# A change to a kernel

A Trainium2 kernel in Tile. Each change is traced through the code before it is run; then its result is given, and at the end why.

## The inputs

From the reference program:

~~~python
D_MODEL = 1024
BATCH = 1
SEQ = 512
DEPTH = 1
CTX_LEN = 256
GRID_W = 64
MIX_W = D_MODEL
A_W = MIX_W // 2
A_GROUPS = 4
A_GROUP_DIM = A_W // A_GROUPS
A_CHUNK = 128
ROWS_PER_CHUNK = A_CHUNK // GRID_W
B_W = MIX_W - A_W
B_HEADS = 4
B_HEAD_DIM = B_W // B_HEADS
CONV_K = 3
GDN_CHUNK = 64
N_EXPERTS = 16
EC_CAPACITY = 2
EXPERT_FF = 1024
N_MOD = 6
NORM_EPS = 1e-6
COL_QKV = 3 * B_W
N_STATE_COLS = COL_QKV + 4 * B_HEADS
COL_Z_END = N_STATE_COLS + B_W
IN_COLS = COL_Z_END + 2 * A_W
DEPTH_2 = 2
N_EVEN = (DEPTH_2 + 1) // 2
N_ODD = DEPTH_2 // 2
GROUP_WIDTH = D_MODEL // 2
RET_HEADS = 4
RET_HEAD_DIM = GROUP_WIDTH // RET_HEADS
RET_W = RET_HEADS * RET_HEAD_DIM
RET_THETA = 10000.0
DIFF_HEADS = 4
DIFF_HEAD_DIM = GROUP_WIDTH // (2 * DIFF_HEADS)
DIFF_V_DIM = 2 * DIFF_HEAD_DIM
DIFF_QK_W = 2 * DIFF_HEADS * DIFF_HEAD_DIM
DIFF_V_W = DIFF_HEADS * DIFF_V_DIM
ROPE_THETA = 500000.0
DIFF_ROT_DIM = DIFF_HEAD_DIM // 4
MLA_HEADS = 4
MLA_Q_RANK = 256
MLA_KV_RANK = 128
def setup_inputs(seed=0):
    out = dict(first_inputs(seed))
    for name, value in second_inputs(seed + 1).items():
        if name != "x":
            out[name + "_2"] = value
    return out
def setup_inputs(seed=0):
    import zlib
    import numpy as np
    out = dict(_drawn_inputs(seed))
    spreads = {}
    factors = {'ctx': 3.898,
     'c_ctx': 6.684,
     'norm1_g': 2.727,
     'norm2_g': 4.051,
     'gdn_norm_g': 5.444,
     'gm_norm_g': 5.178,
     'gm_bs': 3.136,
     'b_router': 8.0,
     'ev_lq1_2': 199.0,
     'ev_lk1_2': 6.641,
     'ev_lq2_2': 46.136,
     'ev_lk2_2': 36.112,
     'ev_subln_2': 8.0,
     'od_q_norm_2': 21.59,
     'od_w_uq_2': 4.67,
     'od_kv_norm_2': 23.032,
     'od_gla_w2_f_2': 4.531,
     'od_gla_w2_b_2': 4.426,
     'od_gla_norm_2': 127.049,
     'moe_b_grp_2': 8.0,
     'moe_b_exp_2': 8.0}
    for name, (base, spread) in spreads.items():
        noise = np.random.default_rng([zlib.crc32(name.encode()), seed]).standard_normal(out[name].shape)
        drawn = base * np.exp(spread * noise) if base else spread * noise
        out[name] = jnp.asarray(drawn.astype(out[name].dtype))
    for name, factor in factors.items():
        out[name] = (out[name] * factor).astype(out[name].dtype)
    return out
~~~

## The kernel

This version passes the check below. Parts that the changes do not touch are left out, as marked.

~~~python
import math
from contextlib import ExitStack
import numpy as np
import concourse.bass as bass
import concourse.tile as tile
from concourse import mybir
F32 = mybir.dt.float32
F32R = mybir.dt.float32r
I32 = mybir.dt.int32
AF = mybir.ActivationFunctionType
OP = mybir.AluOpType
AX = mybir.AxisListType
PSUM = bass.MemoryType.PSUM
T = 512
D = 1024
NT = T // 128
KD = D // 128
# ... lines 18 to 20 left out
GRP = 4
# ... lines 22 to 58 left out
def bc(ap, n, at=-1):
    nd = len(ap.shape)
    pos = nd if at == -1 else at
    idx = tuple([slice(None)] * pos + [None] + [slice(None)] * (nd - pos))
    v = ap[idx]
    shape = list(v.shape)
    shape[pos] = n
    return v.to_broadcast(shape)
class Kernel:
    def __init__(self, tc, I, out, dbg=None):
        self.tc, self.nc, self.I, self.out, self.dbg = tc, tc.nc, I, out, dbg or {}
        self.es = ExitStack()
        self.wslot = 0
        self.waiting, self.share = [], 2
        self.order = list(range(NSLOT))
    def timed(self):
        return self.tc.block(schedule_with_timeline_sim=True)
    def setup(self):
        tc, nc = self.tc, self.nc
        self.cp = self.es.enter_context(tc.tile_pool(name="consts", bufs=1))
# ... lines 79 to 87 left out
        self.mod2 = self.cp.tile([128, 2, KD], F32, name="mod2")
        self.mhalf = self.cp.tile([128, 32], F32, name="mhalf")
        nc.gpsimd.memset(self.mhalf, -0.5)
        self.cols, rows = {}, [("final", "final_norm_g", None)] + \
            [(n, n + "_2", l) for n, l in (("ln1_g", 0), ("ln1_b", 0), ("ln2_g", 0), ("ln2_b", 0), ("ln1_g", 1), ("ln1_b", 1))]
        self.ncol = self.cp.tile([128, len(rows) * KD], F32, name="ncol")
        with tc.tile_pool(name="set", bufs=1) as sp, tc.tile_pool(name="setps", bufs=1, space=PSUM) as ps:
# ... lines 95 to 112 left out
    def load_w(self, src, n):
        kt = src.shape[0] // 128
        per = SLOT // n
        out = []
        for k0 in range(0, kt, per):
            m = min(per, kt - k0)
            t = self.slot()[:, :m * n].rearrange("p (k n) -> p k n", k=m)
            self.nc.sync.dma_start(t, src[k0 * 128:(k0 + m) * 128].rearrange("(k p) n -> p k n", p=128))
            out += [t[:, i, :] for i in range(m)]
        return out
# ... lines 123 to 132 left out
        self.work = [[f[:, i * D:(i + 1) * D] for i in range(2)] for f in flat]
    def open_moe(self, rowscale=None):
# ... lines 135 to 143 left out
        self.gs = mp.tile([128, 4], F32, name="gs")
# ... lines 145 to 153 left out
        V = self.nc.vector
        for k in range(NT):
            V.tensor_tensor(self.S[g % 2][:, k].rearrange("p (e s) -> p e s", e=GRP), bc(self.c("slots"), GRP, 1),
                            bc(self.pos[:, k, g * GRP:(g + 1) * GRP], 64), OP.is_equal)
# ... lines 158 to 215 left out
        py = self.mps.tile([128, 512], F32, name="py", bufs=1)
# ... lines 217 to 247 left out
        V = self.nc.vector
# ... lines 249 to 252 left out
        V, A = nc.vector, nc.scalar
        V.tensor_tensor(self.Sx, bc(self.c("slots")[:, :32], NT, 1), bc(self.posx, 32), OP.is_equal)
# ... lines 255 to 299 left out
        py = self.mps.tile([128, 512], F32, name="pg", bufs=2)
# ... lines 301 to 313 left out
    def moe_loop(self, E, load, after, nb=None, rows=()):
# ... lines 315 to 318 left out
        tiles = [(tt, n) for tt in range(NT) for n in range(2)]
        def step(e, W, more=False, then=None):
            g, j, half = e // GRP, e % GRP, e % 2
# ... lines 322 to 363 left out
        for e in range(E):
            W = Ws[e % depth]
# ... lines 366 to 374 left out
            with tc.If(v > 0) as some:
# ... lines 376 to 381 left out
                with several.Else():
                    step(e, W, True, following)
            with some.Else():
                step(e, W, False, following)
        for tt, n in tiles:
# ... lines 387 to 406 left out
    def project_out(self, ps, tag, bufs, tt, lhs, W):
        for n in range(2):
            p = ps.tile([128, 512], F32, name=tag, bufs=bufs)
            for k in range(KD):
                self.nc.tensor.matmul(p, lhs(tt, k), W[k][:, n * 512:(n + 1) * 512], start=(k == 0), stop=(k == KD - 1))
            x = self.X[:, tt, n * 512:(n + 1) * 512]
            self.nc.vector.tensor_tensor(x, x, p, OP.add)
    def residual(self, rows, eng):
        g, b = self.affine
        for t, r in zip(rows, (g, b)):
            if r is not None:
                self.bcast_into(t, r)
                self.nc.scalar.activation(t, t, AF.Copy, scale=ALPHA)
        for tt in range(NT):
            x = self.X[:, tt]
            eng.tensor_tensor(x, x, rows[0], OP.mult)
            if b is not None:
# ... lines 424 to 430 left out
    def tokens2(self, l, ps, lhs, W):
        nc, tc, I = self.nc, self.tc, self.I
        self.open_tokens(512)
        mp = self.mp
        V, A = nc.vector, nc.scalar
        gcol, bcol = self.cols["ln1_g", l], self.cols["ln1_b", l]
# ... lines 437 to 444 left out
        wb = self.work[0][1][:, :KD * 36].rearrange("p (k n) -> p k n", k=KD)
# ... lines 446 to 453 left out
        for tt in range(NT):
            self.project_out(ps, "S", 4, tt, lhs, W)
            x = self.X[:, tt]
            self.layer_norm(x, x, mp)
            xt = self.work[1][tt % 2].rearrange("p (a b) -> p a b", a=KD)
            for hk in range(2):
                p = ps.tile([128, 512], F32, name="tr", bufs=2)
                for kk in range(4):
                    k = hk * 4 + kk
                    nc.tensor.transpose(p[:, kk * 128:(kk + 1) * 128], x[:, k * 128:(k + 1) * 128], self.c("ident"))
# ... lines 464 to 470 left out
    def router2(self, l):
        nc, tc, I = self.nc, self.tc, self.I
        self.open_moe()
        mp, mps = self.mp, self.mps
        E = 32
        V, A = nc.vector, nc.scalar
        lg = self.lg
        sm = lambda name, *s: mp.tile([128, NT] + list(s), F32, name=name)
        G = lg[:, :, 0:4]
# ... lines 480 to 497 left out
        V.tensor_scalar(M, rep, BIG, None, op0=OP.is_ge)
# ... lines 499 to 523 left out
        nbf = self.work[1][0][0:1, :E * 14].rearrange("p (e b) -> p e b", b=14)
        V.tensor_scalar(nbc, pc[0:1, 0:E], 1.0 / 32, -2.0, op0=OP.mult, op1=OP.add)
        V.tensor_tensor(nbf, bc(nbc, 14), bc(self.c("slots")[0:1, 0:14], E, 1), OP.is_gt)
# ... lines 527 to 529 left out
    def moe2(self, l):
        nc, I = self.nc, self.I
        def load(e):
            return (self.load_w(I["moe_w_gate_2"][l, e], 512), self.load_w(I["moe_w_up_2"][l, e], 512),
                    self.load_w(I["moe_w_down_2"][l, e], 1024))
        self.residual(self.work[1], nc.gpsimd)
        last = l == 1
        self.affine = (I["ln2_g_2"][l], I["ln2_b_2"][l])
        self.norm_cols = (self.cols["ln2_g", 0], self.cols["ln2_b", 0])
# ... lines 539 to 548 left out
    def late(self, pool, *names):
        out = []
        for n in names:
# ... lines 552 to 555 left out
            out.append(t)
# ... lines 557 to 559 left out
    def set_order(self, order):
        self.order, self.wslot = list(order), 0
# ... lines 562 to 567 left out
    def stream(self, pool, loads):
        self.loads, self.parts, self.split_pool = list(loads), [], pool
    def parts_ahead(self, count):
        while len(self.parts) < count and self.loads:
            load, n = self.loads[0]
            if not isinstance(load, list):
                load = load()
            w, rest = load[0], load[1:]
            self.loads[:1] = [(rest, n)] if rest else []
            self.parts.append(self.split_w(self.split_pool, w, n))
    def proj(self, banks, ah, al, token_major, ctx=None):
        nc = self.nc
        for k in range(KD):
            self.parts_ahead(3)
            wh, wl = self.parts.pop(0)
            for m in range(len(banks)):
                c = slice(m * 128, (m + 1) * 128)
# ... lines 585 to 593 left out
            self.fill(self.share)
    def fill(self, share):
        while share > 0 and self.waiting:
            n, f = self.waiting.pop(0)
            f()
            share -= n
    def mixer1(self):
        nc, tc, I = self.nc, self.tc, self.I
        V, A, G = nc.vector, nc.scalar, nc.gpsimd
        R = self.R
# ... lines 604 to 610 left out
        qT = R(8, 0, 2048).rearrange("p (h t) -> p h t", h=4)
# ... lines 612 to 617 left out
        self.m1 = m1 = {"uT": uT, "ybT": R(7, 0, 2048).rearrange("p (t h j) -> p t h j", t=4, h=4),
                        "gt1": R(5, 0, 1024), "gt2": R(5, 1024, 512)}
        self.set_order(range(8))
# ... lines 621 to 623 left out
        pp = e2.enter_context(tc.tile_pool(name="m1p", bufs=1))
        ps = e2.enter_context(tc.tile_pool(name="m1ps", bufs=1, space=PSUM))
# ... lines 626 to 636 left out
        lmod = lambda j: self.load_w(I["w_mod"][0, :, j * 512:(j + 1) * 512], 512)
        lkey = lambda r: self.load_w(I["w_in"][0, r * 512:r * 512 + 512, 512:1024], 512)
        wmod = {j: lmod(j) for j in (0, 2)}
# ... lines 640 to 648 left out
        turn = [0]
        def ptr(names=("tr",)):
            turn[0] += 1
            return ps.tile([128, 512], F32, name=names[turn[0] % len(names)], bufs=1)
# ... lines 653 to 656 left out
        cols = mp.tile([128, 100], F32, name="cols")
        A.activation(cols, p[:, :100], AF.Copy)
        scT = mp.tile([128, KD, 32], F32, name="scT")
        G.memset(scT, 0.0)
        for j in range(2):
            A.activation(scT[:, :, j], cols[:, 8 * j:8 * j + 8], AF.Silu)
        cw = cols[:, 40:76]
# ... lines 664 to 667 left out
        for i in (2, 3, 4, 5, 0, 1):
# ... lines 669 to 675 left out
            for hk in range(2):
                p = ptr(PJ)
                for kk in range(4):
                    k = hk * 4 + kk
                    nc.tensor.transpose(p[:, kk * 128:(kk + 1) * 128], xn[:, k * 128:(k + 1) * 128], ident)
# ... lines 681 to 686 left out
        def mod_cols(ps, pool, tag, j, W, out, bias):
            ms = self.mod_chunk(ps, pool, W, tag)
            p = ps.tile([128, 512], F32, **tag)
            for d in range(4):
                nc.tensor.matmul(p[:, 2 * d:2 * d + 2], ms[:, d * 128:(d + 1) * 128], self.c("sel2")[:, 0:2], start=(d == 0),
                                 stop=(d == 3), skip_group_check=True)
            n = out.shape[2]
            V.tensor_tensor(out, p[:, 0:8].rearrange("p (d j) -> p d j", j=2)[:, :, 0:n], bc(bias, n), OP.add)
        def inputs(i):
            for j in (i, 2 + i):
                mod_cols(ps, pp, {"name": "tr", "bufs": 1}, j, wmod[j], modc[:, 4 * j:4 * j + 4], cols[:, 24 + 4 * j:28 + 4 * j])
            sc = modc[:, 8 + 4 * i:12 + 4 * i]
            V.scalar_tensor_tensor(sc, sc, 1.0, bc(cols[:, 16 + 4 * i:20 + 4 * i], 2), op0=OP.add, op1=OP.mult)
# ... lines 700 to 705 left out
        wmod.update((j, lmod(j)) for j in (1, 3))
        Wk += lkey(1)
        self.set_order([2, 3, 0, 1])
        m6 = lambda n, *s: mp.tile([128, 6] + list(s), F32, name=n)
        Gc, neG, egl, ew, ct = m6("Gc", 8), m6("neG", 8), m6("egl", 8), m6("ew", 8), m6("ct", 8)
# ... lines 711 to 716 left out
        half = mp.tile([128, 32], F32, name="half")
        G.memset(half, 0.5)
# ... lines 719 to 735 left out
        win = lambda c0, n=512: self.load_w(I["w_in"][0, :, c0:c0 + n], n)
# ... lines 737 to 739 left out
        hd = lambda m: slice(m * 128, (m + 1) * 128)
        def after_ab():
# ... lines 742 to 760 left out
            V.tensor_tensor(ew, pG[:, 48:96].rearrange("p (t u) -> p t u", u=8), Gc, OP.subtract)
            A.activation(egl, pG[:, 48:96].rearrange("p (t u) -> p t u", u=8), AF.Exp)
            A.activation(ew, ew, AF.Exp)
# ... lines 764 to 767 left out
        def after_k():
            for m in range(4):
                norms(kTc[:, m], 256, lambda t: slice(t * 4 + m, t * 4 + m + 1))
                norms(kT[:, m], 512, lambda t: slice(8 + t * 4 + m, 9 + t * 4 + m))
            V.tensor_scalar(nkr, nmp[:, 0:24].rearrange("p (t h) -> p t h", h=4), 1e-6, None, op0=OP.add)
            V.reciprocal(rk2, nkr)
            G.tensor_tensor(nk.rearrange("p t h -> p (t h)"), nkr.rearrange("p t h -> p (t h)"), half[:, :24], OP.pow)
# ... lines 775 to 781 left out
        def after_q():
            for m in range(4):
                norms(qT[:, m], 512, lambda t: slice(24 + t * 4 + m, 25 + t * 4 + m))
# ... lines 785 to 812 left out
        def block_products(t):
            kt, tk = (kT, slice((t - 2) * 128, (t - 1) * 128)) if t >= 2 else (kTc, slice(t * 128, (t + 1) * 128))
            p = ptr().rearrange("p (h t) -> p h t", h=4)
            for h in range(4):
                nc.tensor.matmul(p[:, h], kt[:, h, tk], kt[:, h, tk], start=(h == 0), stop=True, skip_group_check=True)
            kk = pp.tile([128, 4, 128], F32, name="sqk", tag="vt", bufs=3)
            A.activation(kk, p, AF.Copy)
            kkd = mp.tile([128, 4, 32], F32, name="kkd", bufs=2)
            for q in range(4):
                r = slice(32 * q, 32 * q + 32)
                G.tensor_copy(kkd[r], kk[r, :, r])
            nc.sync.dma_start(mat(dK[16 * t:16 * t + 16]).rearrange("(h q) i j -> (q i) h j", q=4), kkd)
            nc.sync.dma_start(dP[128 * t:128 * t + 128], kk.rearrange("p h t -> p (h t)"))
        def substitution(b):
# ... lines 827 to 833 left out
            def start():
                for d in range(2):
                    dst = slice(d * o, d * o + o)
# ... lines 837 to 853 left out
            def part(out, x, y, i, c, j):
                w = tmp[:n, :i * c * j].rearrange("p (i c j) -> p i c j", i=i, c=c)
                V.tensor_tensor(w, bc(x, c, 2), bc(y, i, 1), OP.mult)
                V.tensor_reduce(out, w, AX.X, OP.add)
            turned = lambda ap: ap.rearrange("p c i -> p i c")
            lo, hi = slice(0, 8), slice(8, 16)
            def below(i, c):
                j = slice(c.start // 8 * 8, 16)
                part(turned(N3[:, c, 16 + i.start:16 + i.stop]), N3[:, 16 + i.start:16 + i.stop, j], X3[:, c, j],
                     i.stop - i.start, c.stop - c.start, j.stop - j.start)
            def corner(i, c):
                part(turned(X3[:, c, 16 + i.start:16 + i.stop]), turned(X3[:, 16:16 + i.stop, 16 + i.start:16 + i.stop]),
# ... lines 866 to 875 left out
            return [(0, start), (2, decay), (2, product)] + \
                [(0.4 + k * k / 240, lambda k=k: row(k)) for k in range(1, 16)] + \
                [(1.2, lambda i=i, c=c: below(i, slice(c, c + 4))) for c in (0, 4) for i in (lo, hi)] + \
                [(1.2, lambda c=c: below(slice(0, 16), slice(c, c + 4))) for c in (8, 12)] + \
                [(1.2, lambda a=a: corner(*a)) for i, n in ((lo, 2), (hi, 4)) for a in ((i, slice(16 * c // n, 16 * (c + 1) // n)) for c in range(n))] + \
                [(0.6, finish)]
        later = None
# ... lines 883 to 885 left out
        for what, c0 in blocks:
            if what == "ab":
# ... lines 888 to 893 left out
                later()
                later = None
# ... lines 896 to 899 left out
                first = substitution(0)
                for n, f in first[:3]:
                    f()
                self.waiting = [(1, lambda t=t: block_products(t)) for t in range(2, 6)] + \
                    [(1, lambda m=m: rows_k(m)) for m in range(4)] + first[3:]
# ... lines 905 to 907 left out
            if what == "k":
                self.waiting = [(6, lambda: None), (2, lambda: inputs(1))]
# ... lines 910 to 915 left out
            if what in "kqv":
                f0, dst, dstc = {"k": (4, kT, kTc), "v": (8, vT, vTc), "q": (0, qT, None)}[what]
                for m in range(4):
                    conv(B[m], 512, f0 + m, dst[:, m])
                    if dstc is not None and m % 2:
                        for i in (m - 1, m):
                            conv(pc[i], 256, f0 + i, dstc[:, i])
            if later:
                later()
            later = {"k": after_k, "v": after_v, "q": after_q}.get(what)
            if what == "v":
                self.waiting += substitution(1)
# ... lines 928 to 948 left out
            elif what == "u":
# ... lines 950 to 954 left out
                for gr in range(4):
                    A.activation(uT[:, gr], B[gr], AF.Gelu)
                    p = ptr(("tr", "pc0", "pc1"))
                    for t in range(NT):
                        c = slice(t * 128, (t + 1) * 128)
# ... lines 960 to 965 left out
            nc.sync.dma_start(self.dbg["uT"], uT)
        self.fill(1000)
        e2.close()
        e3 = ExitStack()
        gp = e3.enter_context(tc.tile_pool(name="gdn", bufs=1))
        e5 = ExitStack()
        gs = e5.enter_context(tc.tile_pool(name="gdnps", bufs=1, space=PSUM))
        O = self.X[:, :, 0:512].rearrange("p t (h d) -> p t h d", h=4)
        UF, T64 = [[], []], []
        for d in range(2):
            for j in range(3):
                UF[d].append(gp.tile([128, 4, 128], F32, name=f"uf{d}{j}"))
                G.memset(UF[d][j], 0.0)
            T64.append(gp.tile([128, 4, 64], F32, name=f"t64{d}"))
            G.memset(T64[d], 0.0)
        gt = lambda n, b=2: gp.tile([128, 4, 128], F32, name=n, bufs=b)
        sm = lambda n, w=32, b=2: gp.tile([128, 4, w], F32, name=n, bufs=b)
        pA = lambda: gs.tile([128, 4, 128], F32, name="pA", bufs=2)
# ... lines 984 to 990 stand in the diff
        def build_T(t, d, j):
            lat = t >= 2
            tk = slice((t - 2) * 128, (t - 1) * 128) if lat else slice(t * 128, (t + 1) * 128)
            kt = kT if lat else kTc
            u0 = 4 * d
            gb, kk = gt("gb", 3), gt("kk", 3)
            fl = lambda x: x.rearrange("p h t -> p (h t)")
            r0 = 24 * d + 4 * t
            nc.sync.dma_start(fl(gb), dGr[r0:r0 + 4].rearrange("(o h) t -> o (h t)", o=1).to_broadcast([128, 512]))
            nc.sync.dma_start(fl(kk), dP[128 * t:128 * t + 128])
            ED = gt("ED")
            for h in range(4):
                V.scalar_tensor_tensor(ED[:, h], gb[:, h], Gc[:, t, u0 + h:u0 + h + 1], self.c("maskb" if d else "maskf"),
                                       op0=OP.subtract, op1=OP.min)
# ... lines 1005 to 1011 stand in the diff
            for h in range(4):
# ... lines 1013 to 1025 stand in the diff
            blocks = mat((dY if d else dX)[b][16 * u:16 * u + 16]).rearrange("(h q) i j -> q i h j", q=4)
# ... lines 1027 to 1032 stand in the diff
            nQ = sm("nQ")
            p = pJ()
            for a in (0, 64):
                for h in range(4):
                    nc.tensor.matmul(p[dst(a), h, :32], M3[src(a), h, dst(a)], Tc[src(a), h], start=(h == 0), stop=True,
# ... lines 1038 to 1044 stand in the diff
                    nc.tensor.matmul(p[dst(a), h, :32], Uf[dst(a), h, dst(a)], Pc[dst(a), h], start=(h == 0), stop=True,
                                     skip_group_check=True, tile_position=(dst(a).start, dst(a).start))
# ... lines 1047 to 1053 stand in the diff
                G.tensor_copy(T6[a + q:a + q + 32, :, q:q + 32], Tc[a + q:a + q + 32])
            G.tensor_copy(T6[dst(a), :, src(a).start - a:src(a).start - a + 32], nQ[dst(a)])
            o = 64 - a
            sA, sO = slice(a, a + 64), slice(o, o + 64)
            p = pJ()
            for h in range(4):
# ... lines 1060 to 1073 stand in the diff
            kt, ktk, vv = (kT, ktok, vn) if lat else (kTc, ktokc, vnc)
            hd = lambda h: slice(h * 128, (h + 1) * 128)
            u0 = 4 * d
            v4 = vv[:, ti].rearrange("p (h e) -> p h e", h=4)
            r = gt("r")
            if S[d] is not None:
                p = pS()
# ... lines 1081 to 1094 stand in the diff
                    nc.tensor.matmul(po[:, h], qg[:, h], S[d][:, h], start=(h == 0), stop=False, skip_group_check=True)
                for h in range(4):
                    nc.tensor.matmul(po[:, h], AT[:, h], vp[:, h], start=False, stop=True, skip_group_check=True)
                if ti in seen:
                    V.tensor_tensor(O[:, ti], O[:, ti], po, OP.add)
# ... lines 1100 to 1107 stand in the diff
            for h in range(4):
                if S[d] is None:
                    A.activation(Sn[:, h], p[:, h], AF.Copy)
                else:
                    V.scalar_tensor_tensor(Sn[:, h], S[d][:, h], egl[:, t, u0 + h:u0 + h + 1], p[:, h], op0=OP.mult, op1=OP.add)
            S[d] = Sn
        order = ((0, 1, 2, 3, 4, 5), (1, 0, 5, 4, 3, 2))
        def norm_out(t):
            o2 = gt("r")
            st = gp.tile([128, 12], F32, name="ost", bufs=2)
            for h in range(4):
                A.activation(o2[:, h], O[:, t, h], AF.Square, accum_out=st[:, h:h + 1])
            V.tensor_tensor(st[:, 4:8], rq[:, t], rq[:, t], OP.mult)
            V.tensor_tensor(st[:, 0:4], st[:, 0:4], st[:, 4:8], OP.mult)
# ... lines 1122 to 1127 stand in the diff
            p = pS()
            for h in range(4):
                nc.tensor.transpose(p[:, h], y[:, h], ident)
            A.activation(m1["ybT"][:, t], p, AF.Copy)
        gt2 = m1["gt2"]
        mtag = {"name": "pJ", "bufs": 3}
        def mod_row(j, W):
            ms = self.mod_chunk(gs, gp, W, mtag)
            br = gp.tile([128, 512], F32, name="br")
            nc.sync.dma_start(br, I["b_mod"][0:1, j * 512:(j + 1) * 512].to_broadcast([128, 512]))
            p = gs.tile([128, 512], F32, **mtag)
            nc.tensor.matmul(p, self.c("selb"), ms, start=True, stop=True)
            if j < 6:
                V.tensor_tensor(m1["gt1"][:, (j - 4) * 512:(j - 3) * 512], p, br, OP.add)
            else:
                r = slice(64 * (j - 10), 64 * (j - 10) + 64)
# ... lines 1144 to 1151 stand in the diff
                    P[t, n] = gs.tile([128, 512], F32, name="pA", bufs=2)
# ... lines 1153 to 1203 stand in the diff
        mp = self.mp
        E = 16
        wr = mp.tile([128, KD, E], F32, name="wr")
        nc.sync.dma_start(wr, I["w_router"][0].rearrange("(k p) n -> p k n", p=128))
        br = self.bcast_row(mp, "br", I["b_router"][0], E)
        self.gt2 = mp.tile([128, 512], F32, name="gt2")
        G.tensor_copy(self.gt2, m1["gt2"])
        self.mod = (self.mod2[:, 0], self.mod2[:, 1])
        pl = gs.tile([128, 512], F32, name="pJ", bufs=3)
        for i, t in enumerate(tiles):
# ... lines 1214 to 1223 stand in the diff
            for hk in range(2):
                q = gs.tile([128, 512], F32, name="pS", bufs=3)
                for kk in range(4):
                    k = hk * 4 + kk
                    nc.tensor.transpose(q[:, kk * 128:(kk + 1) * 128], f[:, k * 128:(k + 1) * 128], ident)
                for kk in range(4):
                    k = hk * 4 + kk
                    self.modulate(k, ft[:, k], q[:, kk * 128:(kk + 1) * 128])
            for k in range(KD):
                nc.tensor.matmul(pl[:, t * E:(t + 1) * E], ft[:, k], wr[:, k], start=(i == 0 and k == 0),
                                 stop=(k == KD - 1), skip_group_check=True)
            A.activation(self.xh[:, t], f, AF.Copy)
            V.tensor_tensor(self.xl[:, t], f, self.xh[:, t].bitcast(F32), OP.subtract)
        self.lg = mp.tile([128, NT, E], F32, name="lg")
        V.tensor_tensor(self.lg, pl[:, :NT * E].rearrange("p (t e) -> p t e", t=NT), bc(br, NT, 1), OP.add)
        e5.close()
        es.close()
        self.set_order([8, 9, 10, 11, 0, 1, 2, 3, 4, 5, 6, 7])
    def mod_chunk(self, ps, pool, W, tag):
        nc = self.nc
        p = ps.tile([128, 512], F32, **tag)
        for i in range(2):
            for q in range(4):
                nc.tensor.matmul(p[32 * q:32 * q + 32], self.scT[:, 2 * q + i], W[2 * q + i], start=(i == 0), stop=(i == 1),
# ... lines 1248 to 1251 left out
    def router1(self):
        nc = self.nc
        V, A = nc.vector, nc.scalar
# ... lines 1255 to 1257 left out
        E = 16
        sm = lambda name, *s: mp.tile([128, NT] + list(s), F32, name=name)
# ... lines 1260 to 1270 left out
        cur = self.work[0][0][:E, :T]
        A.activation(cur, pt[:E], AF.Copy)
        top = mp.tile([E, 8], F32, name="top")
        for r in range(8):
            V.max(top, cur)
            V.match_replace(cur, top, cur, -1.0)
        msk = self.work[0][1][:E].rearrange("p (a t) -> p a t", a=2)
        V.tensor_scalar(msk[:, 0], cur, 0.0, None, op0=OP.is_lt)
# ... lines 1279 to 1286 left out
    def moe1(self):
        I = self.I
        def load(e):
            return tuple(self.load_w(I[n][0, e], 1024) for n in ("w_gate", "w_up", "w_down"))
        def after(tt):
            st = self.mp.tile([128, 2], F32, name="rms", bufs=2)
            self.rms_norm(self.X[:, tt], self.X[:, tt], self.work[1][tt % 2], st)
        self.moe_loop(16, load, after)
        self.affine = (I["final_norm_g"], None)
        self.norm_cols = (self.cols["final", 0], None)
        self.moe_stack.close()
    def x_transposed(self, pool, ps, tag, bufs, xtag):
# ... lines 1299 to 1302 left out
        for k in range(KD):
# ... lines 1304 to 1307 left out
            if b is None:
# ... lines 1309 to 1316 left out
        V, h = self.nc.vector, rd // 2
# ... lines 1318 to 1321 left out
    def tile_transposes(self, ps, tag, bufs, src, dst, scale=1.0):
# ... lines 1323 to 1327 left out
    def mixer2(self):
        nc, tc, I = self.nc, self.tc, self.I
        V, A, G = nc.vector, nc.scalar, nc.gpsimd
        R = self.R
        fm = lambda s: R(s, 0, 2048).rearrange("p (h t) -> p h t", h=4)
        qT, kT, rv, rg, dqT, dkT, dv = (fm(s) for s in range(4, 11))
        retT, difT = fm(11), fm(4)
        self.set_order(range(4))
# ... lines 1336 to 1338 left out
        pp = e2.enter_context(tc.tile_pool(name="m2p", bufs=1))
        ps = e2.enter_context(tc.tile_pool(name="m2ps", bufs=1, space=PSUM))
        w_in = lambda j: self.load_w(I["ev_w_in_2"][0, :, j * 512:(j + 1) * 512], 512)
# ... lines 1342 to 1367 left out
        G.iota(dist, [[1, 896]], base=-384, channel_multiplier=-1, allow_small_or_imprecise_dtypes=True)
        G.tensor_scalar(dneg, dist, -1.0, 0.0, op0=OP.mult, op1=OP.max)
        G.tensor_scalar(dist, dist, 0.0, None, op0=OP.max)
# ... lines 1371 to 1378 left out
        def retention():
            for h in range(4):
                SP = pp.tile([128, NT, T], F32, name="SP", bufs=1)
                for a in range(NT):
                    p = ps.tile([128, 512], F32, name="at", bufs=2)
                    nc.tensor.matmul(p, kT[:, h, a * 128:(a + 1) * 128], qT[:, h], start=True, stop=True)
                    V.tensor_tensor(SP[:, a], p, tab[:, h, 384 - 128 * a:896 - 128 * a], OP.mult)
                p = ps.tile([128, 512], F32, name="at", bufs=2)
# ... lines 1387 to 1404 left out
        for j, what in enumerate(("rq", "rk", "rv", "rg", "dq", "dk", "dv")):
            B = [ps.tile([128, 512], F32, name=f"pj{m}", bufs=1) for m in range(4)]
            self.proj(B, ah, al, True)
            for t in range(NT):
                tk = slice(t * 128, (t + 1) * 128)
                if what in ("rq", "rk"):
# ... lines 1411 to 1413 left out
                    self.tile_transposes(ps, "tr", 2, x, (qT if what == "rq" else kT)[:, :, tk], 1.0 if what == "rq" else 128.0 ** -0.5)
                elif what in ("dq", "dk"):
# ... lines 1416 to 1420 left out
                    self.tile_transposes(ps, "tr", 2, x.rearrange("p (h j) d -> p h (j d)", j=2), (dqT if what == "dq" else dkT)[:, :, tk])
# ... lines 1422 to 1432 left out
        dp = e3.enter_context(tc.tile_pool(name="m2d", bufs=1))
        ds = e3.enter_context(tc.tile_pool(name="m2ds", bufs=1, space=PSUM))
        self.layout(ds, ("po", 1), ("S", 4), ("tr", 2))
        for t in range(NT):
            tk = slice(t * 128, (t + 1) * 128)
            po = ds.tile([128, 4, 128], F32, name="po", bufs=1)
            for h in range(4):
                mx = dp.tile([128, 8], F32, name="mx", bufs=4)
                E = []
                for j in range(2):
                    pr = slice(64 * j, 64 * j + 64)
                    p = ds.tile([128, 512], F32, name="S", bufs=4)
                    nc.tensor.matmul(p, dqT[pr, h, tk], dkT[pr, h], start=True, stop=True)
# ... lines 1446 to 1449 left out
                    E.append(e)
# ... lines 1451 to 1478 left out
            self.tile_transposes(ds, "tr", 2, o, difT[:, :, tk], sub)
        W = self.load_w(I["ev_w_out_2"][0], 1024)
        self.tokens2(0, ds, lambda tt, k: (retT if k < 4 else difT)[:, k % 4, tt * 128:(tt + 1) * 128], W)
        e3.close()
        es.close()
        self.set_order([5, 6, 7, 8, 9, 10, 0, 1, 2, 3, 11, 4])
    def mixer3(self):
        nc, tc, I = self.nc, self.tc, self.I
        V, A, G = nc.vector, nc.scalar, nc.gpsimd
        R = self.R
# ... lines 1489 to 1493 left out
        self.set_order(range(4))
# ... lines 1495 to 1499 left out
        pp = e2.enter_context(tc.tile_pool(name="m3p", bufs=1))
        ps = e2.enter_context(tc.tile_pool(name="m3ps", bufs=1, space=PSUM))
        win = lambda c0, n: self.load_w(w_in[:, c0:c0 + n], n)
# ... lines 1503 to 1527 left out
        gb = mp.tile([128, 4], F32, name="gb")
        A.activation(gb, p[:, 0:4], AF.Copy)
        B = pj()
        self.proj([x[:, :416] for x in B], ah, al, True)
        for t in range(NT):
            tk = slice(t * 128, (t + 1) * 128)
# ... lines 1534 to 1565 left out
            for x, dst in ((xq, qTm), (xk, kTm)):
# ... lines 1567 to 1569 left out
                A.activation(dst[0:96, :, tk], h4(p[0:96]), AF.Copy)
# ... lines 1571 to 1575 left out
        for d in range(2):
            la = R(5, 0, 1024).rearrange("p (b t) -> p b t", b=2)
            for b in range(2):
                p = ptr()
                nc.tensor.matmul(p, w2[96:128, d, b * 128:(b + 1) * 128], lr[96:128], start=True, stop=True, tile_position=(96, 0))
                bias = gb[:, 2 * d + b:2 * d + b + 1]
# ... lines 1582 to 1587 left out
                for c in range(NT):
                    s = slice(c * 128, (c + 1) * 128)
# ... lines 1590 to 1600 left out
        for dst in (gv, gg):
            B = pj()
            self.proj(B, ah, al, True)
            for t in range(NT):
                A.activation(dst[:, t], B[t], AF.Copy if dst is gv else AF.Silu)
                if dst is gg:
# ... lines 1607 to 1611 left out
        dp = e4.enter_context(tc.tile_pool(name="m3d", bufs=1))
# ... lines 1613 to 1617 left out
        AT = dp.tile([128, NT, 4, 128], F32, name="AT")
# ... lines 1619 to 1625 left out
        def score_pair(c, p):
            for q in range(2):
                r = slice(64 * q, 64 * q + 64)
                for i in range(2):
                    s = slice((c + i) * 128, (c + i + 1) * 128)
# ... lines 1631 to 1633 left out
        ATv = AT.rearrange("p c (b q) t -> p c b q t", q=2)
        def scores(c, tri, first):
            p = [ds.tile([128, 2, 2, 128], F32, name="S", bufs=4) for q in range(2)]
            score_pair(c, p)
            for q in range(2):
                dst, m = ATv[:, c:c + 2, :, q], bc(bc(tri, 2, 1), 2, 1)
                if first:
# ... lines 1641 to 1645 left out
        for d in range(2):
# ... lines 1647 to 1663 left out
            for j in range(3):
# ... lines 1665 to 1676 left out
                for q in range(2):
                    r = slice(64 * q, 64 * q + 64)
# ... lines 1679 to 1695 left out
        with tc.If(v > 0):
            V.memset(AT, 0.0)
            for d in range(2):
                tri = lstr if d else self.c("uinc")
                for i in range(8):
                    if i == 7 and d:
                        break
                    if i < 7:
# ... lines 1704 to 1707 left out
                        V.tensor_tensor(view(dd), cv, cv[:, :, at:at + 1].to_broadcast(list(cv.shape)), OP.subtract)
# ... lines 1709 to 1724 left out
        for c in range(NT):
            s = slice(c * 128, (c + 1) * 128)
            po = ds.tile([128, 4, 128], F32, name="po", bufs=1)
            for h in range(4):
                nc.tensor.matmul(po[:, h], AT[:, c, h], gv[:, c, h * 128:(h + 1) * 128], start=(h == 0), stop=False, skip_group_check=True)
# ... lines 1730 to 1737 left out
        for t in range(NT):
            tk = slice(t * 128, (t + 1) * 128)
            po = ds.tile([128, 4, 128], F32, name="po", bufs=1)
            zz = ap.tile([128, 4], F32, name="zz", bufs=2)
            for h in range(4):
                mx = ap.tile([128, 2], F32, name="mx", bufs=4)
                p = ds.tile([128, 512], F32, name="S", bufs=4)
                nc.tensor.matmul(p, qTm[0:96, h, tk], kTm[0:96, h], start=True, stop=True)
# ... lines 1746 to 1757 left out
            self.tile_transposes(ds, "tr", 2, o, mlaT[:, :, tk])
        W = self.load_w(I["od_w_out_2"][0], 1024)
        self.tokens2(1, ds, lambda tt, k: (mlaT if k < 4 else glaT)[:, k % 4, tt * 128:(tt + 1) * 128], W)
        e3.close()
        es.close()
        self.set_order([6, 7, 8, 9, 10, 11, 0, 1, 2, 3, 4, 5])
    def rms_heads(self, pool, po, mul, tag):
        V, A = self.nc.vector, self.nc.scalar
# ... lines 1766 to 1774 left out
def build(tc, I, out, dbg=None):
# ... lines 1776 to 1787 left out
def kernel(**inputs):
# ... lines 1789 to 1792 left out
    for name, a in list(inputs.items()) + [("consts", CONST_ARRAY)]:
# ... lines 1794 to 1801 left out
~~~

## The check

Each version is built for the chip and then run in the instruction-level simulator with its race detector on. The run must end, and the outputs must be finite and agree with the reference within bounds. A version can fail by a data race, a semaphore race, a deadlock, NaN or inf, wrong values, a read of memory that it has not written, or a refusal by the build. The simulator fills memory that was never written with NaN and refuses most reads of bytes that still belong to an earlier tile. Tile gives a tile its slot at its first write; tiles of one tag take their slots in the order in which the code first writes them, while other ready work may be reordered; a deadlock over slots is found when the kernel is built.

## Change 1, to the kernel above

~~~diff
--- before.py
+++ after.py
@@ -984,7 +984,7 @@
         pJ = lambda: gs.tile([128, 4, 128], F32, name="pJ", bufs=3)
         pS = lambda: gs.tile([128, 4, 128], F32, name="pS", bufs=3)
         S = [None, None]
-        seen, QK = set(), {}
+        seen, built = set(), {}
         def mm4(p, l, r, st=True, sp=True):
             for h in range(4):
                 nc.tensor.matmul(p[:, h], l(h), r(h), start=st and h == 0, stop=sp, skip_group_check=True)
@@ -1005,7 +1005,7 @@
             A.activation(ED, ED, AF.Exp)
             qg = None
             if lat:
-                qg = gt("qg")
+                qg = gt("qg", 4)
                 A.activation(qg, gb, AF.Exp)
                 G.tensor_tensor(qg, qg, qT[:, :, tk], OP.mult)
             M3 = gt("M3")
@@ -1013,13 +1013,10 @@
                 V.scalar_tensor_tensor(M3[:, h], kk[:, h], ct[:, t, u0 + h:u0 + h + 1], ED[:, h], op0=OP.mult, op1=OP.mult)
             AT = None
             if lat:
-                if t not in QK:
-                    p = pA()
-                    mm4(p, lambda h: kt[:, h, tk], lambda h: qT[:, h, tk])
-                    QK[t] = gt(f"qk{t}", 1)
-                    A.activation(QK[t], p, AF.Copy)
-                AT = gt("AT")
-                V.tensor_tensor(AT, QK[t], ED, OP.mult)
+                p = pA()
+                mm4(p, lambda h: kt[:, h, tk], lambda h: qT[:, h, tk])
+                AT = gt("AT", 4)
+                V.tensor_tensor(AT, p, ED, OP.mult)
             b, u = unit(t, d)
             Tc = Tall[1 + d][:, u % 4] if b else Tall[0][:, u]
             Uf = UF[d][j % 3]
@@ -1027,6 +1024,7 @@
             for q in range(4):
                 r = slice(32 * q, 32 * q + 32)
                 nc.sync.dma_start(Uf[r, :, r], blocks[q])
+            yield
             Pc = sm("Pc")
             src = lambda a: slice(a + 32, a + 64) if d else slice(a, a + 32)
             dst = lambda a: slice(a, a + 32) if d else slice(a + 32, a + 64)
@@ -1038,7 +1036,7 @@
                                      skip_group_check=True, tile_position=(src(a).start, dst(a).start))
             for a in (0, 64):
                 A.activation(Pc[dst(a)], p[dst(a), :, :32], AF.Copy)
-            self.fill(1)
+            yield
             p = pJ()
             for a in (0, 64):
                 for h in range(4):
@@ -1047,7 +1045,7 @@
             for a in (0, 64):
                 A.activation(nQ[dst(a)], p[dst(a), :, :32], AF.Copy, scale=-1.0)
                 V.transpose(Uf[src(a), :, dst(a)], nQ[dst(a)])
-            self.fill(1)
+            yield
             a = 64 if d else 0
             T6 = T64[d]
             for q in (0, 32):
@@ -1060,14 +1058,15 @@
                 nc.tensor.matmul(p[sO, h, :64], M3[sA, h, sO], T6[sA, h], start=(h == 0), stop=True, skip_group_check=True)
             P6 = sm("P6", 64)
             A.activation(P6[sO], p[sO, :, :64], AF.Copy)
-            self.fill(1)
+            yield
             p = pJ()
             for h in range(4):
                 nc.tensor.matmul(p[sA, h, :64], P6[sO, h], Uf[sO, h, sO], start=(h == 0), stop=True, skip_group_check=True)
             A.activation(Uf[sA, :, sO], p[sA, :, :64], AF.Copy, scale=-1.0)
-            self.fill(1)
-            return qg, AT, Uf
-        def scan(t, d, qg, AT, Uf):
+            yield
+            built[d, j] = qg, AT, Uf
+        def scan(t, d, j):
+            qg, AT, Uf = built.pop((d, j))
             lat = t >= 2
             tk = slice((t - 2) * 128, (t - 1) * 128) if lat else slice(t * 128, (t + 1) * 128)
             ti = t - 2 if lat else t
@@ -1081,14 +1080,16 @@
                 mm4(p, lambda h: kt[:, h, tk], lambda h: S[d][:, h])
                 for h in range(4):
                     V.scalar_tensor_tensor(r[:, h], p[:, h], neG[:, t, u0 + h:u0 + h + 1], v4[:, h], op0=OP.mult, op1=OP.add)
-                self.fill(1)
+                yield
             else:
                 r = v4
             p = pS()
             mm4(p, lambda h: Uf[:, h], lambda h: r[:, h])
             vp = gt("vp")
             V.tensor_tensor(vp, p, bc(ct[:, t, u0:u0 + 4], 128), OP.mult)
-            self.fill(1)
+            yield
+            wp = gt("wp")
+            G.tensor_tensor(wp, vp, bc(ew[:, t, u0:u0 + 4], 128), OP.mult)
             if lat:
                 po = pS()
                 for h in range(4):
@@ -1100,8 +1101,7 @@
                 else:
                     seen.add(ti)
                     A.activation(O[:, ti], po, AF.Copy)
-            wp = gt("wp")
-            G.tensor_tensor(wp, vp, bc(ew[:, t, u0:u0 + 4], 128), OP.mult)
+            yield
             p = pS()
             mm4(p, lambda h: ktk[:, ti, hd(h)], lambda h: wp[:, h])
             Sn = gp.tile([128, 4, 128], F32, name=f"S{d}", bufs=2)
@@ -1122,6 +1122,7 @@
             V.tensor_scalar(st[:, 0:4], st[:, 0:4], 1.0 / 128, 1e-6, op0=OP.mult, op1=OP.add)
             self.rsqrt(st[:, 8:12], st[:, 0:4], 4)
             V.tensor_tensor(st[:, 8:12], st[:, 8:12], rq[:, t], OP.mult)
+            yield
             y = gt("vp")
             V.tensor_tensor(y, O[:, t], bc(st[:, 8:12], 128), OP.mult)
             G.tensor_tensor(y, y, zg[:, t].rearrange("p (h e) -> p h e", h=4), OP.mult)
@@ -1144,8 +1145,7 @@
                 V.tensor_tensor(gt2[r], p[r], br[r], OP.add)
         dXp = dram_t("dXp", T)
         gt1 = m1["gt1"]
-        tiles = (2, 1, 3, 0)
-        P = {}
+        P, W = {}, []
         def part(t, n, ks):
             for k in ks:
                 if k % 4 == 0:
@@ -1153,51 +1153,66 @@
                 l = uT[:, k, t * 128:(t + 1) * 128] if k < 4 else m1["ybT"][:, t, k - 4]
                 nc.tensor.matmul(P[t, n], l, W[k][:, n * 512:(n + 1) * 512], start=(k % 4 == 0), stop=(k % 4 == 3))
             return P[t, n]
-        def first(t, n):
+        def staged(t, n, half):
             tk, c = slice(t * 128, (t + 1) * 128), slice(n * 512, (n + 1) * 512)
             xs = self.X[:, 2 + n, 512:1024]
-            nc.sync.dma_start(xs, I["x"][0, tk, c])
-            p = part(t, n, (3,))
+            nc.sync.dma_start(xs, dXp[tk, c] if half else I["x"][0, tk, c])
+            p = part(t, n, (4 * half + 3,))
             tmp = gp.tile([128, 512], F32, name="cv", bufs=2)
             V.tensor_tensor(tmp, p, gt1[:, c], OP.mult)
             V.tensor_tensor(xs, xs, tmp, OP.add)
             nc.sync.dma_start(dXp[tk, c], xs)
-        later = [f for t in tiles for n in range(2)
-                 for f in [(1, lambda k=k, t=t, n=n: part(t, n, (k,))) for k in range(3)] + [(1, lambda t=t, n=n: first(t, n))]]
-        chunks = {2: (6, 0), 3: (7, 1), 4: (4, 2), 5: (5, 3), 6: (10, 5), 7: (11, 6), 8: (8, 7), 9: (9, 8)}
-        loads = {s: j for j, s in chunks.values()}
+        def pieces(t, half):
+            return [f for n in range(2) for f in
+                    [(1, lambda k=k, n=n: part(t, n, (k,))) for k in range(4 * half, 4 * half + 3)] + [(1, lambda n=n: staged(t, n, half))]]
+        lmods = lambda j: Wm.update({j: lmod(j)})
+        def modulation(j, then):
+            if j in (4, 5, 10, 11):
+                mod_row(j, Wm[j])
+            else:
+                i = j - 6
+                mod_cols(gs, gp, mtag, j, Wm[j], self.mod2[:, 1 - i // 2, 4 * (i % 2):4 * (i % 2) + 4].rearrange("p (d o) -> p d o", o=1),
+                         cols[:, 76 + 4 * i:80 + 4 * i])
+            then()
+        def wout(h):
+            W.extend(self.load_w(I["w_out"][0, 512 * h:512 * h + 512], 1024))
+            self.set_order([3, 0])
+        tiles = (2, 1, 3, 0)
+        work = [[], [(6, 8), (7, 9)], [(8, None), (9, 4)], [(4, 5), (5, 10)], [(10, 11), (11, -1)], [], []]
         Wm = {}
-        wout = lambda h: self.load_w(I["w_out"][0, 512 * h:512 * h + 512], 1024)
-        pend = None
         self.set_order([1, 2, 3, 0])
-        for s in range(6):
+        lmods(6)
+        lmods(7)
+        for s in range(7):
+            todo = []
             for d in range(2):
-                n = 2 * s + d
-                cur = (order[d][s], d) + build_T(order[d][s], d, s)
-                if pend:
-                    scan(*pend)
-                    if n >= 9:
-                        norm_out((2, 1, 3)[n - 9])
-                pend = cur
-                if n in chunks:
-                    j = chunks[n][0]
-                    if j in (4, 5, 10, 11):
-                        mod_row(j, Wm[j])
-                    else:
-                        i = j - 6
-                        mod_cols(gs, gp, mtag, j, Wm[j], self.mod2[:, 1 - i // 2, 4 * (i % 2):4 * (i % 2) + 4].rearrange("p (d o) -> p d o", o=1),
-                                 cols[:, 76 + 4 * i:80 + 4 * i])
-                if n == 4:
-                    W = wout(0)
-                    self.set_order([3, 0])
-                if n == 5:
-                    self.waiting = later
-                if n in loads:
-                    Wm[loads[n]] = lmod(loads[n])
-        W += wout(1)
-        scan(*pend)
+                if s > 0:
+                    todo.append(scan(order[d][s - 1], d, s - 1))
+                if s < 6:
+                    todo.append(build_T(order[d][s], d, s))
+            if s == 6:
+                todo += [norm_out(2), norm_out(1)]
+            mods = [lambda j=j, n=n: modulation(j, (lambda: wout(0)) if n is None else (lambda: wout(1)) if n < 0 else (lambda: lmods(n)))
+                    for j, n in work[s]]
+            turn = 0
+            while todo:
+                for g in list(todo):
+                    if next(g, self) is self:
+                        todo.remove(g)
+                    self.fill(1)
+                turn += 1
+                if mods and turn % 2:
+                    mods.pop(0)()
+            for f in mods:
+                f()
+            if s == 3:
+                self.waiting = [f for t in tiles for f in pieces(t, 0)]
+            if s == 6:
+                self.waiting += pieces(2, 1) + pieces(1, 1)
         V.scalar_tensor_tensor(self.mod2[:, 0], self.mod2[:, 0], 1.0, cols[:, 92:100], op0=OP.add, op1=OP.mult)
-        norm_out(0)
+        for t in (3, 0):
+            for _ in norm_out(t):
+                pass
         self.fill(1000)
         e3.close()
         self.open_tokens(1024)
@@ -1214,10 +1229,11 @@
             x = self.X[:, t]
             nc.sync.dma_start(x, dXp[t * 128:(t + 1) * 128])
             f = self.work[0][i % 2]
-            for n in range(2):
-                c = slice(n * 512, (n + 1) * 512)
-                V.tensor_tensor(f[:, c], part(t, n, range(4, 8)), gt1[:, c], OP.mult)
-                V.tensor_tensor(x[:, c], x[:, c], f[:, c], OP.add)
+            if i > 1:
+                for n in range(2):
+                    c = slice(n * 512, (n + 1) * 512)
+                    V.tensor_tensor(f[:, c], part(t, n, range(4, 8)), gt1[:, c], OP.mult)
+                    V.tensor_tensor(x[:, c], x[:, c], f[:, c], OP.add)
             st = mp.tile([128, 2], F32, name="rms", bufs=2)
             self.rms_norm(x, f, f, st)
             ft = self.work[1][i % 2].rearrange("p (a b) -> p a b", a=KD)
~~~

### Trace

1. The diff in order.
 - `seen, QK` becomes `seen, built`: a dict keyed `(d, j)`.
 - `qg` goes from 2 to 4 buffers and `AT` from 2 to 4. The `qk{t}` tiles go, and `AT` is now read straight from a `pA` PSUM tile.
 - `build_T` becomes a generator: `self.fill(1)` becomes `yield`, and the result goes into `built`.
 - `scan` becomes a generator. `wp` moves ahead of `po`, and yields follow `r`, `vp` and `po`.
 - `norm_out` gains one `yield` before `y = gt("vp")`.
 - `first` becomes `staged(t, n, half)`, with `pieces` building the queue. `modulation`, `wout` and `work` replace `chunks`.
 - The main loop runs 7 rounds, taking the generators in turn.
 - The router section skips the second half of the projection for i = 0 and 1.

2. Space. One `gt` tile is 4·128·4 = 2048 bytes per partition. `qg` +2 and `AT` +2 add 8192. `QK` held t = 2..5, four tiles, so 8192 goes. The net change is zero.

3. Operands of the new `AT`. `V.tensor_tensor(AT, p, ED, OP.mult)` has one PSUM input and one SBUF input. The Trainium skill's PSUM page allows one PSUM tensor input on VectorE, so this is legal. `wp` on `G` reads `vp` and `ew`, both SBUF, so GpSimd does not touch PSUM.

4. Does `built.pop((d, j))` find its key? In round s, `scan(order[d][s-1], d, s-1)` and `build_T(.., d, s)` are queued. Build s-1 finished in round s-1, because `while todo` drains every generator. The `built[d, j] = ...` line runs after the last yield, on the resumption that ends the generator. The key is there.

5. Lifetimes across a round. `qg` and `AT` of d = 0, 1 in index s are written in round s and read in round s+1, while the new pair is being made: four live at most, four buffers. `Uf = UF[d][j % 3]` has the scan using j-1 and the build using j, which are distinct. `M3` has one tile per direction live, two buffers. `T6` is per direction. These close.

6. `pA`, two buffers, shared with `P[t, n]`. From the end of s = 3 `self.waiting` holds the pieces; `fill(1)` takes one at a time, so one `P` is open across about four fills. A build's `pA` tile is written and read before its first yield, so one slot serves both builds in turn. The allocator takes slots from a free pool, so no ring position is forced. No cycle here.

7. Weights. Under order `[1, 2, 3, 0]` lmods 6 takes slots 1 and 2 and 7 takes 3 and 0; 8 takes 1 and 2 and 9 takes 3 and 0. After modulation 8, `wout(0)` takes slots 1 and 2 and the order becomes `[3, 0]`. Then 4, 5, 10, 11 and `wout(1)` each take 3 and 0 (the definition of `slot` is left out). Each load is issued after the modulation that read the slot's earlier content. `W[0..3]` exists from s = 2, before the pieces run at s = 4; `W[4..7]` from s = 4, before `pieces(2, 1)`. Closed on the printed lines.

8. `norm_out(2)` and `norm_out(1)` in round 6: is `O` complete? Index 2 is t = 4: forward scanned in round 5, backward (position 3) in round 4. Index 1 is t = 3: forward in round 4, backward in round 5. Both complete. Round 6 scans t = 5 (index 3) and t = 2 (index 0), which are not the normed ones.

9. Slots in rounds 1 to 5. With only scans and builds, `r`, `vp` and `wp` have two users and two buffers, and each `pS` tile is written and read between two yields. A middle round, s = 3: scan0 takes `r`, scan1 takes `r`; next turn both read them. Closed.

10. Round 6 by hand: `todo = [scan0, scan1, norm_out(2), norm_out(1)]`. `S[d]` is set, so each scan has its first yield.
 - Turn 1: scan0 writes a `pS` tile and `r0`; scan1 writes a `pS` tile and `r1`; each `norm_out` writes `o2 = gt("r")` and yields after `st`.
 - Turn 2: scan0 writes `pS` tile a and `vp0`; scan1 writes `pS` tile b and `vp1`; `norm_out(2)` writes `y = gt("vp")` and then `p = pS()` tile c by transposes of `y`; `norm_out(1)` writes `y'` and tile e likewise.
 - Turn 3: scan0 writes `wp` and `po = pS()` tile f, and reads `vp0` in `mm4`-style matmuls; scan1 writes tile g and reads `vp1`.

11. Is the third `r` a deadlock? `o2` needs `r0` freed. `r0`'s last reader is the turn 2 matmul into tile a. Tile a stands behind only turn 1 `pS` tiles, whose readers have run, and does not depend on `o2`. That work is ready and may move ahead. It frees `r0`, so `o2` follows. Closed.

12. Is the third `vp` one? `gt("vp")` has `b=2`, and `vp0` and `vp1` hold both slots. `y` can be first written only when one is freed. The readers of `vp0` are `G.tensor_tensor(wp, vp, ...)` and `nc.tensor.matmul(po[:, h], AT[:, h], vp[:, h], start=False, ...)`, since t = 5 and t = 2 both have `lat` true. So `vp0` lives until its `po` tile f is written, and `vp1` until tile g.
 Can tile f go ahead? It is of tag `pS`, and tags are first written in code order: a, b, c, e, f, g. Tile c is first written by `nc.tensor.transpose(p[:, h], y[:, h], ident)`, which needs `y`. So f waits for c, c waits for `y`, `y` waits for a `vp` slot, and that slot waits for f or g. Both `vp` holders sit behind c, so no other slot comes free. Having three `pS` buffers does not help, because the block is the order of first writes.

13. Can reordering open it? The matmuls of `po` cannot precede c within the tag, and `y` cannot share a slot still to be read. Nothing else releases a `vp` tile: those of round 5 were released earlier and their slots are what `vp0` and `vp1` took.

14. Remaining places. `staged` with half = 1 reads `dXp` that half = 0 wrote, through tracked DRAM. `rms_norm(x, f, f, st)` for i < 2 takes `f` as scratch by its argument position; its body is left out. No other fault appears on the printed lines.

15. Forecast: the circle `y` → `vp` slot → `po` → `pS` order → transposes of `y` follows from the code order of round 6 on every schedule. The build should stop on a slot deadlock before any simulation starts.

Verdict before the run: it deadlocks (chance of passing: 5 in 100).

### Result

The version deadlocked.

~~~text
DeadlockException: Deadlock detected!
Tile ost_3608 (needed by I-3613, InstTensorTensor from kernel.py::1120) is waiting for a slot of tag 'ost' (without tag= or offset=, a tile's tag is its name) of pool 'gdn' (bufs=2); all of that tag's slots are held by ost_3509, ost_3520.
Tile vp_3544 (needed by I-3545, InstTensorTensor from kernel.py::1127) is waiting for a slot of tag 'vp' (without tag= or offset=, a tile's tag is its name) of pool 'gdn' (bufs=2); all of that tag's slots are held by vp_3535, vp_3542.
If the tiles on a line above must be live at the same time, raise bufs= for their tag or give some of them another tag.
  line 1814, in kernel: with tile.TileContext(nc) as tc:
~~~

## Trying a fix

Step 12 found it: vp_3544 is `y`, the slots' holders vp_3535 and vp_3542 are both scans' `vp`. ost_3608, the tail's `st`, waits behind ost_3509 and ost_3520, kept by the stalled norms. `y` needs another tag; `r` costs no space and `o2` is finished scratch.

~~~diff
--- before.py
+++ after.py
@@ -1124,5 +1124,5 @@
             V.tensor_tensor(st[:, 8:12], st[:, 8:12], rq[:, t], OP.mult)
             yield
-            y = gt("vp")
+            y = gt("r")
             V.tensor_tensor(y, O[:, t], bc(st[:, 8:12], 128), OP.mult)
             G.tensor_tensor(y, y, zg[:, t].rearrange("p (h e) -> p h e", h=4), OP.mult)
~~~

The `r` order becomes r0, r1, `o2`, `o2` again, `y`, `y` again. Both scan tiles are freed by matmuls ahead of the transposes in the `pS` order, and each `o2` by its squares, so each `y` finds a slot. The scans alone use `vp`. Tags, shapes and buffer counts are unchanged, so space is too. The remaining risk is a second fault, in left-out lines or in the staged second half, that the deadlock hid. Chance of passing: 85 in 100.

The patched version passed the check.

The pass confirms that moving `y` alone to `r` ends the deadlock, and that nothing it hid fails the check; the patched version was not run on a chip. The patch cures the fault and keeps the whole change. It gives up a little slack: the `o2` of `norm_out(3)` may now wait for an earlier `y` to be transposed. By the same orders a third `vp` buffer would also open the circle, at 2048 bytes per partition, if the space allows; that was not built.

## Why change 1 failed

Tiles of one tag are first written in code order, the stated rule of Tile that decides the case; a slot held in one tag can therefore wait on the order of first writes in another.

The kernel before the change has the same `y = gt("vp")`, but ran each `scan(*pend)` whole before it called `norm_out`. Where a scan taken by then has a `po`, that `po` therefore stood ahead of the norm's transposes in the `pS` order, so the `vp` it reads could be freed.

On a chip. The build stops while the instructions are being ordered, so no program exists and nothing reaches a chip.

The trace in hindsight. The cause was right. Step 12 decided it, and step 11's closing of `r` holds as well: the message names no `r` tile, and the patched version passes with `y` added to that tag. Step 2 holds when recounted: `qg` and `AT` add 4 tiles of 2048 bytes, 8192, against four `QK` tiles removed. The trace did not mention `ost`, which the message also lists, as a consequence of the same block.

Step 14 left the body of `rms_norm` open. The first run did not settle this, since the build stopped first; the patched version keeps the call and passes, which agrees with step 14's reading.

To carry over. When sequential calls become interleaved generators, write out the tile requests across all generators for each round whose mix differs, the last round included, and check whether a tile that waits for a full tag must be consumed by a first write that stands ahead, within a second tag, of the writes that free the first.
